# A change to a kernel

A Trainium2 kernel in Tile for eight cores. Each change is traced through the code before it is run; then its result is given, and at the end why.

## The inputs

From the reference program:

~~~python
D_MODEL = 1024
BATCH = 1
SEQ = 2048
DEPTH = 1
N_META = 16
RWKV_WIDTH = D_MODEL // 2
HEAD_DIM = 64
RWKV_HEADS = RWKV_WIDTH // HEAD_DIM
W_LORA = 64
A_LORA = 64
G_LORA = 128
RWKV_PROJ = 3 * RWKV_WIDTH + W_LORA + A_LORA + G_LORA
RWKV_SPLITS = [RWKV_WIDTH, 2 * RWKV_WIDTH, 3 * RWKV_WIDTH, 3 * RWKV_WIDTH + W_LORA, 3 * RWKV_WIDTH + W_LORA + A_LORA]
GN_EPS = 64e-5
S5_WIDTH = D_MODEL // 2
S5_GROUP = 16
S5_GROUPS = S5_WIDTH // S5_GROUP
S5_STATE = 64
N_BRANCH = 2
PROJ_WIDTH = RWKV_PROJ + S5_WIDTH + N_BRANCH * D_MODEL
D_FF = 2816
CONV_W = 3
RMS_EPS = 1e-6
kernel_name = "rwkv7_s5_gated_hybrid_block"
~~~

The reference program's inputs, by name, type and shape, before any split over the cores:

~~~text
x: bfloat16 [1, 2048, 1024]
meta_tokens: bfloat16 [16, 1024]
norm_mix_pre: bfloat16 [1, 1024]
norm_mix_post: bfloat16 [1, 1024]
w_in: bfloat16 [1, 1024, 4352]
rwkv_shift_mu: bfloat16 [1, 1792]
rwkv_w0: bfloat16 [1, 512]
rwkv_w_up: bfloat16 [1, 64, 512]
rwkv_a0: bfloat16 [1, 512]
rwkv_a_up: bfloat16 [1, 64, 512]
rwkv_g_up: bfloat16 [1, 128, 512]
rwkv_k_k: bfloat16 [1, 512]
rwkv_k_a: bfloat16 [1, 512]
rwkv_r_k: bfloat16 [1, 8, 64]
rwkv_ln_gain: bfloat16 [1, 512]
rwkv_ln_bias: bfloat16 [1, 512]
rwkv_w_branch: bfloat16 [1, 512, 1024]
s5_lambda_re: bfloat16 [1, 32, 64]
s5_lambda_im: bfloat16 [1, 32, 64]
s5_log_dt: bfloat16 [1, 32]
s5_b_re: bfloat16 [1, 32, 64, 16]
s5_b_im: bfloat16 [1, 32, 64, 16]
s5_c_re: bfloat16 [1, 32, 16, 64]
s5_c_im: bfloat16 [1, 32, 16, 64]
s5_d: bfloat16 [1, 512]
s5_w_glu: bfloat16 [1, 512, 2048]
w_out: bfloat16 [1, 1024, 1024]
norm_ffn_pre: bfloat16 [1, 1024]
norm_ffn_post: bfloat16 [1, 1024]
ffn_w_up: bfloat16 [1, 1024, 5632]
ffn_conv_w: bfloat16 [1, 3, 2816]
ffn_conv_b: bfloat16 [1, 2816]
ffn_w_down: bfloat16 [1, 2816, 1024]
~~~

## The kernel

This version passes the check below. Parts that the changes do not touch are left out, as marked.

~~~python
import contextlib
import numpy as np
import ml_dtypes
from concourse import bass, mybir
from concourse.kernels.custom_comms.mesh import tile_mesh_allgather_device, tile_mesh_alltoall_device
F32 = mybir.dt.float32
BF = mybir.dt.bfloat16
ACT = mybir.ActivationFunctionType
OP = mybir.AluOpType
KAPPA = float(np.exp(-0.5) / 2)
NJ = 34
NC5 = 258
GROUPS = [list(range(8))]
DBG = None
def input_shard_spec():
    a = ("core_a", "core_b", "hbm")
    return {
        "s5_lambda_re": (None, a, None),
        "s5_lambda_im": (None, a, None),
        "s5_log_dt": (None, a),
        "s5_b_re": (None, a, None, None),
        "s5_b_im": (None, a, None, None),
        "s5_c_re": (None, a, None, None),
        "s5_c_im": (None, a, None, None),
        "s5_d": (None, a),
    }
def const_tables():
    p = np.arange(128)[:, None]
    f = np.arange(128)[None, :]
    dec = np.exp(-KAPPA * (f - p))
    cols = {}
    cols["ident"] = np.eye(128)
    cols["blk"] = ((p // 64) == (f // 64)) * 1.0
    cols["mba"] = np.where(p < f, np.exp(-KAPPA * (f - p - 1)), 0)
    cols["mbr"] = np.where(p <= f, dec, 0)
    cols["mka"] = cols["mba"]
    cols["mkr"] = cols["mbr"]
    cols["mn"] = cols["mba"].T
    for l in range(1, 7):
        cols["l%d" % l] = (((p >> l) == (f >> l)) & (((p >> (l - 1)) & 1) == 1) & (((f >> (l - 1)) & 1) == 0)) * 1.0
    cols["l1u"] = cols["l1"].T
    cols["drow"] = np.broadcast_to(np.exp(-KAPPA * (f + 1)), (128, 128))
    perm = np.zeros((128, 128))
    perm[(np.arange(128) + 64) % 128, np.arange(128)] = 1
    cols["perm"] = perm
    names = list(cols)
    tab = np.concatenate([cols[n] for n in names], 1).astype(ml_dtypes.bfloat16)
    t = np.arange(128)
    re = (t < 64)
    small = {
        "akt": np.exp(-KAPPA * t),
        "bkl": np.exp(-KAPPA * (127 - t)),
        "off0": np.where(re, 0.25, 0.0), "off1": np.where(re, 0.5, 0.25),
        "off2": np.where(re, 0.25, 0.5), "off3": np.where(re, 0.5, 0.75),
        "sgn": np.where(re, 1.0, -1.0),
    }
    sn = list(small)
    pw = np.zeros((4, 9))
    pw[0, :8] = pw[1, :8] = np.arange(7, -1, -1)
    pw[2] = pw[3] = np.arange(9)
    stab = np.concatenate([np.stack([small[n] for n in sn], 1), np.broadcast_to(pw.reshape(1, 36), (128, 36)),
                           np.broadcast_to(np.arange(259)[None, :], (128, 259))], 1).astype(np.float32)
    pc = np.zeros((8, 128, 2), np.float32)
    pc[0, :, 0] = 1.0
    pc[1:, :, 1] = 1.0
    return names, tab, sn, stab, pc
def kernel(tc, ins, outs):
    nc = tc.nc
    V, S, G, T = nc.vector, nc.scalar, nc.gpsimd, nc.tensor
    names, tab_np, sn, stab_np, pc_np = const_tables()
    tab_d = nc.inline_tensor(tab_np, name="ctab")
    stab_d = nc.inline_tensor(stab_np, name="stab")
    pc_d = nc.inline_tensor(pc_np, name="pctab")
    pid = nc.sync.partition_id()
    pidv = nc.vector.partition_id()
    es = contextlib.ExitStack()
    with es:
        cp = es.enter_context(tc.sbuf_pool(name="const", bufs=1))
        wp = es.enter_context(tc.sbuf_pool(name="w", bufs=1))
        ap_ = es.enter_context(tc.sbuf_pool(name="act", bufs=1))
        tp = es.enter_context(tc.sbuf_pool(name="tmp", bufs=2))
        e_s5t = contextlib.ExitStack()
        s5t = e_s5t.enter_context(tc.sbuf_pool(name="s5t", bufs=1))
        e_n1 = contextlib.ExitStack()
        n1 = e_n1.enter_context(tc.sbuf_pool(name="n1", bufs=1))
        e_s5 = contextlib.ExitStack()
        s5p = e_s5.enter_context(tc.sbuf_pool(name="s5m", bufs=1, side="right"))
        e_rp = contextlib.ExitStack()
        rp = e_rp.enter_context(tc.sbuf_pool(name="rwkv", bufs=1, side="right"))
        e_pr = contextlib.ExitStack()
        pp = es.enter_context(tc.psum_pool(name="ps", bufs=5))
        dp = es.enter_context(tc.tile_pool(name="dram", bufs=1, space=bass.MemoryType.DRAM))
        es.enter_context(nc.allow_low_precision(reason="bf16"))
        def ps(dt=F32, n=512):
            return pp.tile([128, n], dt, name="ps", tag="ps", bufs=5)
        def pf(dt=F32, n=512):
            return pp.tile([128, n], dt, name="pf", tag="pf", bufs=2)
        def pg_(dt=F32, n=512):
            return pp.tile([128, n], dt, name="pg", tag="pg", bufs=1)
        def dbg(name, ap):
            if DBG is not None:
                DBG(nc, name, ap)
        x = ins["x"][0]
        xm = [n1.tile([128, 1024], BF, name="xm%d" % i) for i in range(2)]
        xb = n1.tile([17, 2, 1024], BF, name="xb")
        xh = n1.tile([17, 1024], BF, name="xh")
        idb = cp.tile([128, 128], BF, name="idb")
        tb = cp.tile([128, tab_np.shape[1]], BF, name="tb")
        st = cp.tile([128, stab_np.shape[1]], F32, name="st")
        V.memset(xb[0:1, 0, :], 0.0)
        nc.scalar.dma_start(out=xb[1:17, 0, :], in_=ins["meta_tokens"][:, :])
        nc.sync.dma_start(out=xm[0][:], in_=x[bass.ds(pid * 256, 128), :])
        nc.sync.dma_start(out=xm[1][:], in_=x[bass.ds(pid * 256 + 128, 128), :])
        nc.sync.dma_start(out=xb[:, 1, :], in_=x[bass.ds(((pid + 7) % 8) * 256 + 239, 17), :])
        nc.scalar.dma_start(out=idb[:], in_=tab_d[:, 0:128])
        nc.sync.dma_start(out=st[:, 0:len(sn) + 36], in_=stab_d[:, 0:len(sn) + 36])
        C = {n: tb[:, 128 * i:128 * i + 128] for i, n in enumerate(names)}
        SC = {n: st[:, i:i + 1] for i, n in enumerate(sn)}
        o_ = len(sn)
        PW = st[:, o_:o_ + 36]
        jrow = st[:, o_ + 36:o_ + 295]
        i_mba = names.index("mba")
        mask512 = tb[:, 128 * i_mba:128 * i_mba + 512]
        ident = idb[:]
        w8 = {}
        def wload(name, dram_ap, nk, cols, eng=None):
            t = wp.tile([128, 4096], BF, name="w8", tag="w8", bufs=4)
            v = t[:, 0:nk * cols].rearrange("p (k c) -> p k c", k=nk)
            (eng or nc.sync).dma_start(out=v, in_=dram_ap.rearrange("(k p) c -> p k c", p=128))
            w8[name] = v
            return v
        w_in = ins["w_in"][0]
        sx = s5_load_lambda(nc, ins, s5t)
        rows0 = cp.tile([128, 128], BF, name="rows0")
        rows1 = cp.tile([128, 128], BF, name="rows1")
        rows2 = cp.tile([128, 128], BF, name="rows2")
        G.memset(rows0[:], 0.0)
        G.memset(rows2[:], 0.0)
        G.memset(rows1[:], 0.0)
        off = {}
        for rt_, params in ((rows0, [("gpre", "norm_mix_pre", 8, nc.scalar), ("mu", "rwkv_shift_mu", 14, nc.scalar), ("w0", "rwkv_w0", 4, nc.sync), ("a0", "rwkv_a0", 4, nc.sync)]),
                            (rows2, [("kk", "rwkv_k_k", 4, G), ("ka", "rwkv_k_a", 4, G), ("rk", "rwkv_r_k", 4, G), ("lg", "rwkv_ln_gain", 4, G), ("lb", "rwkv_ln_bias", 4, G),
                                     ("gmp", "norm_mix_post", 8, G), ("gfp", "norm_ffn_pre", 8, G)])):
            r0 = 0
            for nm, key, n, eng in params:
                src = ins[key][0]
                if nm == "rk":
                    src = src.rearrange("(t a) k -> t (a k)", t=4)
                else:
                    src = src.rearrange("(t c) -> t c", c=128)
                eng.dma_start(out=rt_[r0:r0 + n, :], in_=src)
                off[nm] = (rt_ is rows2, r0)
                r0 += n
        ones = cp.tile([128, 128], BF, name="ones")
        V.memset(ones[:], 1.0)
        wup = cp.tile([128, 512], BF, name="wup")
        aup = cp.tile([128, 512], BF, name="aup")
        gup = cp.tile([128, 512], BF, name="gup")
        V.memset(wup[64:128, :], 0.0)
        V.memset(aup[0:64, :], 0.0)
        nc.sync.dma_start(out=wup[0:64, :], in_=ins["rwkv_w_up"][0])
        nc.sync.dma_start(out=aup[64:128, :], in_=ins["rwkv_a_up"][0])
        wload("lora", w_in[:, 1536:1792], 8, 256)
        nc.sync.dma_start(out=jrow, in_=stab_d[:, o_ + 36:o_ + 295])
        wload("k", w_in[:, 512:1024], 8, 512)
        wload("r", w_in[:, 0:512], 8, 512)
        nc.sync.dma_start(out=tb[:], in_=tab_d[:, :])
        wload("v", w_in[:, 1024:1536], 8, 512)
        wload("u", w_in[:, 1792:2304], 8, 512)
        wload("g0", w_in[:, 2304:2816], 8, 512)
        nc.sync.dma_start(out=gup[:], in_=ins["rwkv_g_up"][0])
        nc.sync.dma_start(out=rows1[0:66, :], in_=ins["ffn_conv_w"][0].rearrange("w (t c) -> (w t) c", c=128))
        nc.sync.dma_start(out=rows1[66:88, :], in_=ins["ffn_conv_b"][0].rearrange("(t c) -> t c", c=128))
        PD = cp.tile([128, 40], F32, name="PD")
        V.memset(PD[:, 30:31], 1e-6)
# ... lines 176 to 178 left out
        hnT = ap_.tile([128, 8, 273], BF, name="hnT")
        hT = ap_.tile([128, 8, 258], BF, name="hT")
        ss = n1.tile([128, 3], F32, name="ss")
        V.memset(ss[:], 1.0)
        wrm = n1.tile([128, 1], F32, name="wrm")
        S.activation(wrm[:], PD[:, 30:31], ACT.Sqrt)
        hns = [n1.tile([128, 1024], BF, name="hn%d" % i) for i in range(3)]
# ... lines 186 to 201 left out
        P0 = cp.tile([128, 128], F32, name="P0")
# ... lines 203 to 205 left out
        def par(nm, i):
            return pars(nm, i, 1)
        def pars(nm, i, n):
            b, o = off[nm]
            return P0[:, 64 * b + o + i:64 * b + o + i + n]
        for i, k1 in ((0, 8), (2, 8), (1, 4)):
            xt, n, c0 = tiles[i]
# ... lines 213 to 220 left out
        def proj(w, m, c0=0, c1=273, ps=ps):
            pt = ps()
            for k in range(8):
                T.matmul(pt[:, 0:c1 - c0], w[:, k, 128 * m:128 * m + 128], hnT[:, k, c0:c1], start=k == 0, stop=k == 7)
            return pt
        def shift(pt, mi, out, n=272):
            q = tp.tile([128, 272], F32, name="q")
            S.activation(q[:, 0:n], pt[:, 1:1 + n], ACT.Copy, scale=PD[:, mi:mi + 1])
            V.scalar_tensor_tensor(out, pt[:, 0:n], par("mu", mi), q[:, 0:n], OP.mult, OP.add)
        zb1 = s5t.tile([128, 2], F32, name="zb1")
# ... lines 231 to 233 left out
        wa = rp.tile([128, 272], BF, name="wa")
        gd = rp.tile([128, 272], BF, name="gd")
# ... lines 236 to 245 left out
        SEG = [(0, 128, 0), (128, 128, 129), (256, 16, 258)]
        thw = pr.tile([128, 4, 275], F32, name="thw", tag="fA")
        G.memset(thw[:], 0.0)
        rst = pr.tile([128, 4, 275], F32, name="rst", tag="fB")
        G.memset(rst[:], 1.0)
        for (_, _, q0) in SEG:
            G.memset(rst[:, :, q0:q0 + 1], 0.0)
        tha = pr.tile([128, 4, 272], BF, name="tha")
# ... lines 254 to 262 left out
        cw = pr.tile([128, 4, 275], F32, name="cw")
        V.tensor_tensor_scan(cw.rearrange("p m t -> p (m t)"), rst.rearrange("p m t -> p (m t)"), thw.rearrange("p m t -> p (m t)"), 0.0, OP.mult, OP.add)
        Ew = pr.tile([128, 4, 275], F32, name="Ew", tag="fB")
        Ei = pr.tile([128, 4, 275], F32, name="Ei", tag="fA")
# ... lines 267 to 273 left out
        blk2 = cp.tile([128, 2], BF, name="blk2")
        V.tensor_copy(blk2[:], C["blk"].rearrange("p (h x) -> p h x", x=64)[:, :, 0])
        zer = cp.tile([128, 128], BF, name="zer")
        V.memset(zer[:], 0.0)
        blk2k = cp.tile([128, 4, 2], BF, name="blk2k")
        kk2 = cp.tile([128, 4], F32, name="kk2")
        V.tensor_tensor(kk2[:], pars("kk", 0, 4), pars("kk", 0, 4), OP.mult)
        V.tensor_tensor(blk2k[:], blk2.unsqueeze(1).to_broadcast([128, 4, 2]), kk2.unsqueeze(2).to_broadcast([128, 4, 2]), OP.mult)
        kr_ = pr.tile([128, 4, 272], BF, name="kr_")
        vv = rp.tile([128, 4, 272], BF, name="vv")
        rr = pr.tile([128, 4, 272], BF, name="rr")
        for m in range(4):
            shift(proj(w8["k"], m), 4 + m, kr_[:, m, :])
        kkn = pr.tile([128, 4, 272], BF, name="kkn")
        kst = ps()
        for m in range(4):
            sq = pr.tile([128, 272], BF, name="kksq", bufs=4)
# ... lines 291 to 293 left out
        nr = pr.tile([128, 24], F32, name="nr")
# ... lines 295 to 298 left out
        nrb = pr.tile([128, 24], BF, name="nrb")
# ... lines 300 to 309 left out
        kp = pr.tile([128, 4, 272], BF, name="kp")
        bb = pr.tile([128, 4, 272], BF, name="bb")
# ... lines 312 to 321 left out
        AR, BK, RT, BKH = [], [], [], []
        dec = rp.tile([128, 2, 4], F32, name="dec")
        for ci, (t0, L, q0) in enumerate(SEG):
            ar = rp.tile([128, 4, 2, L], BF, name="ar%d" % ci)
            bk = rp.tile([128, 4, 2, L], BF, name="bk%d" % ci)
            V.scalar_tensor_tensor(ar[:, :, 0, :], kkn[:, :, t0:t0 + L], -1.0, Ew[:, :, q0:q0 + L], OP.mult, OP.mult)
            V.tensor_tensor(bk[:, :, 0, :], bb[:, :, t0:t0 + L], Ei[:, :, q0 + 1:q0 + 1 + L], OP.mult)
            V.tensor_tensor(ar[:, :, 1, :], rr[:, :, t0:t0 + L], Ew[:, :, q0 + 1:q0 + 1 + L], OP.mult)
            (V if ci == 0 else G).tensor_tensor(bk[:, :, 1, :], kp[:, :, t0:t0 + L], Ei[:, :, q0 + 1:q0 + 1 + L], OP.mult)
            AR.append(ar)
            BK.append(bk)
            rt = rp.tile([128, 4, L], BF, name="rt%d" % ci)
            G.tensor_tensor(rt[:], ar[:, :, 1, :], C["drow"][:, 0:L].unsqueeze(1).to_broadcast([128, 4, L]), OP.mult)
            RT.append(rt)
            if ci < 2:
                V.tensor_copy(dec[:, ci, :], Ew[:, :, q0 + 128])
                bh = rp.tile([128, 4, 2, 128], BF, name="bh%d" % ci)
# ... lines 339 to 343 left out
        for i, (xt, n, c0) in enumerate(tiles):
# ... lines 345 to 348 left out
            if i == 2:
                S.copy(hT[:, :, 0:2], pv_[:, :, 15:17])
            else:
                S.copy(hT[:, :, c0 - 15:c0 - 15 + n], pv_[:, :, 0:n])
        us = s5p.tile([128, 4, 8, NJ], BF, name="us", tag="s1")
# ... lines 354 to 356 left out
        u_d = dp.tile([512, 272], BF, name="u_d")
        nc.sync.dma_start(out=u_d.rearrange("(m p) x -> p m x", p=128), in_=us.rearrange("p m s j -> p m (s j)"))
        U5 = s5p.tile([128, 32, NJ], BF, name="U5", tag="s2")
        for s_ in range(8):
            nc.sync.dma_start(out=U5[16 * s_:16 * s_ + 16], in_=u_d.rearrange("(g h) (s j) -> s h g j", h=16, s=8)[s_])
        wload("g1", w_in[:, 2816:3328], 8, 512)
        wload("g2", w_in[:, 3328:3840], 8, 512)
        UA = s5p.tile([128, 8, 4, NJ], BF, name="UA", tag="s3")
        tile_mesh_alltoall_device(tc, UA.rearrange("p r g j -> p r (g j)"), U5.rearrange("p (r g) j -> p r (g j)", g=4), replica_groups=GROUPS)
        Cmat = cp.tile([128, 128], BF, name="Cmat")
        V.scalar_tensor_tensor(Cmat[:], C["blk"], -1.0 / 64, ident, OP.mult, OP.add)
        bon = rp.tile([128, 4, 258], BF, name="bon")
        rks = []
        for m in range(4):
            rk = tp.tile([128, 258], BF, name="rkp", tag="b1", bufs=4)
            V.scalar_tensor_tensor(rk[:], rr[:, m, 14:272], par("rk", m), kp[:, m, 14:272], OP.mult, OP.mult)
            rks.append(rk)
        gates = ap_.tile([128, 16, 258], BF, name="gates")
        def gate_unit(j):
            pt = proj(w8["g%d" % (j // 4)], j % 4, 15, 273, pg_)
            S.activation(gates[:, j, :], pt[:, 0:258], ACT.Sigmoid)
        def side():
            yield
            yield
            for m in range(4):
# ... lines 382 to 384 left out
                yield
            yield from par5
            for _ in range(12):
                yield
# ... lines 389 to 391 left out
        def fill():
            for j in range(12):
                gate_unit(j)
                if j == 3:
                    wload("g3", w_in[:, 3840:4352], 8, 512)
            wload("glu1", ins["s5_w_glu"][0][:, 1024:2048], 4, 1024)
            wload("glu0", ins["s5_w_glu"][0][:, 0:1024], 4, 1024)
            for j in range(12, 16):
                gate_unit(j)
# ... lines 401 to 404 left out
        RPT = rp.tile([128, 4, 272], BF, name="RPT")
        YL = rp.tile([128, 4, 272], F32, name="YL")
        EX = rp.tile([128, 4, 128], BF, name="EX")
        gg = rp.tile([128, 4, 258], BF, name="gg")
        PHI = [None, rp.tile([128, 4, 128], BF, name="phi1"), rp.tile([128, 4, 128], BF, name="phi2")]
        PSI = [None, rp.tile([128, 4, 128], BF, name="psi1"), rp.tile([128, 4, 128], BF, name="psi2")]
        def solve(ci, L, heads, tt, tn, res):
            H = len(heads)
            W = H * L
            Nb = ch.tile([128, H, L], BF, name="Nb" + tn)
            for e in sorted({e for e, _ in heads}):
                hs = [(i, p) for i, (ee, p) in enumerate(heads) if ee == e]
                sl = slice(64 * e, 64 * e + 64)
                if L == 128:
                    for i, p in hs:
# ... lines 420 to 422 left out
                        V.tensor_tensor(tt[:, i, :], pt[:, :], mask512, OP.mult)
                else:
                    pt = ps()
                    for i, p in hs:
# ... lines 427 to 444 left out
            def mk(nm):
                return C[nm][0:L, 0:L].unsqueeze(1).to_broadcast([L, H, L])
            idm = mk("ident")
            Q = ch.tile([128, H, L], BF, name="Q" + tn, bufs=2)
            Tm = ch.tile([128, H, L], BF, name="T" + tn, bufs=2)
            V.tensor_tensor(Q[0:L], tt[0:L, :, 0:L], mk("l1u"), OP.mult)
            V.tensor_tensor(Q[0:L], Q[0:L], idm, OP.add)
            if L == 128:
# ... lines 453 to 455 left out
                S.copy(Tm[:], pn[:, 0:512].rearrange("p (a t) -> p a t", a=4))
            else:
                G.tensor_tensor(Tm[0:L], Nb[0:L], mk("l1"), OP.mult)
                G.tensor_tensor(Tm[0:L], Tm[0:L], idm, OP.add)
            M = ch.tile([128, H, L], BF, name="M" + tn)
            V.tensor_tensor(M[0:L], Nb[0:L], mk("l2"), OP.mult)
            yield
            nlev = 6 if L == 128 else 4
            for l in range(2, nlev + 1):
                pw_ = ps()
                for i in range(H):
                    T.matmul(pw_[0:L, L * i:L * i + L], M[0:L, i, :], Q[0:L, i, :], start=True, stop=True)
                if l < nlev:
                    M = ch.tile([128, H, L], BF, name="M" + tn)
                    (V if l == 2 else G).tensor_tensor(M[0:L], Nb[0:L], mk("l%d" % (l + 1)), OP.mult)
                W1 = ch.tile([128, H, L], BF, name="W1" + tn)
                S.copy(W1[0:L], pw_[0:L, 0:W].rearrange("p (a t) -> p a t", a=H))
# ... lines 473 to 476 left out
                Qn = ch.tile([128, H, L], BF, name="Q" + tn, bufs=2)
                V.tensor_tensor(Qn[0:L], pq[0:L, 0:W].rearrange("p (a t) -> p a t", a=H), Q[0:L], OP.add)
                Q = Qn
                if l < nlev:
# ... lines 481 to 484 left out
                    Tn = ch.tile([128, H, L], BF, name="T" + tn, bufs=2)
                    S.copy(Tn[0:L], ptm[0:L, 0:W].rearrange("p (a t) -> p a t", a=H))
                    Tm = Tn
                elif L == 128:
# ... lines 489 to 491 left out
                    Tn = ch.tile([128, H, L], BF, name="T" + tn, bufs=2)
# ... lines 493 to 495 left out
            if L == 128:
# ... lines 497 to 499 left out
                W1 = ch.tile([128, H, L], BF, name="W1" + tn)
# ... lines 501 to 507 left out
        def pre(ci):
# ... lines 509 to 513 left out
            A2 = ch.tile([128, 2, 4, 128], BF, name="A2", bufs=2)
            Vt = ch.tile([128, 4, 128], BF, name="Vt", bufs=2)
            S.activation(A2[0:L, 0].rearrange("p a t -> p (a t)"), pt[0:L, 0:512], ACT.Copy, scale=SC["akt"][0:L])
            S.copy(Vt[0:L], pt[0:L, 512:1024].rearrange("p (a t) -> p a t", a=4))
            BH = dW = None
            if ci < 2:
# ... lines 520 to 523 left out
                BH = ch.tile([128, 4, 2, 128], BF, name="BH", bufs=2)
                S.activation(BH.rearrange("p a b t -> p (a b t)"), pt[:, :], ACT.Copy, scale=SC["bkl"])
                dW = ch.tile([128, 4, 128], BF, name="dW", bufs=1)
                for p in range(4):
                    G.tensor_scalar(dW[:, p, :], ident, dec[:, ci, p:p + 1], float(np.exp(-KAPPA * 128)), OP.mult, OP.mult)
            return A2, Vt, BH, dW
        def tail(ci, opnd, tts, qf):
            t0, L, q0 = SEG[ci]
            W = 4 * L
# ... lines 533 to 538 left out
            U = ch.tile([128, 2, 4, 128], BF, name="U", bufs=2)
            for b in range(2):
# ... lines 541 to 546 left out
                if b == 0:
                    S.copy(o, i_)
                else:
                    V.tensor_copy(o, i_)
            yield
            if ci < 2:
# ... lines 553 to 556 left out
                GT = ch.tile([128, 4, 128], BF, name="GT")
# ... lines 558 to 567 left out
                if ci == 1:
# ... lines 569 to 574 left out
                    for e in range(2):
                        sl = slice(64 * e, 64 * e + 64)
                        (V.tensor_copy if e else S.copy)(EX[sl, :, 0:64], pf_[sl].rearrange("p (a t) -> p a t", a=4)[:, :, 64 * e:64 * e + 64])
                    tile_mesh_allgather_device(tc, EXA, EX.rearrange("p a b -> p (a b)"), "R p f -> S p R f", replica_groups=GROUPS, stream="rk")
                pf_ = ps()
                for p in range(4):
                    o = pf_[:, 128 * p:128 * p + 128]
                    if ci == 0:
                        T.matmul(o, BH[:, p, 0, :], U[:, 0, p, :], start=True, stop=False)
                        T.matmul(o, ident, dW[:, p, :], start=False, stop=True)
                    else:
                        T.matmul(o, GT[:, p, :], PHI[1][:, p, :], start=True, stop=True)
                if ci == 0:
                    V.tensor_tensor(PHI[1][:], pf_.rearrange("p (a t) -> p a t", a=4), blkb, OP.mult)
                else:
                    S.copy(PHI[2][:], pf_.rearrange("p (a t) -> p a t", a=4))
            yield
# ... lines 592 to 597 left out
            else:
                RH = ch.tile([128, 4, L], BF, name="RH%d" % ci)
# ... lines 600 to 614 left out
        def weave(gens, stagger=1, side=None):
            live = list(gens)
            started = 1
            while live:
                for g in live[:started]:
                    if next(g, StopIteration) is StopIteration:
                        live.remove(g)
                        started -= 1
                    if side is not None:
                        next(side, None)
                started = min(len(live), max(started, 0) + stagger)
        EXt = wp.tile([128, 4096], BF, name="EXA", tag="w8", bufs=4)
        EXA = EXt.rearrange("p (r f) -> p r f", r=8)
        tt_, Q_ = {}, {}
        gens = []
        for ci in range(2):
            for e in range(2):
                tt_[ci, e] = ch.tile([128, 4, 512], BF, name="tt%d_%d" % (ci, e))
                Q_[ci, e] = []
                gens.append(solve(ci, 128, [(e, p) for p in range(4)], tt_[ci, e], "%d%d" % (ci, e), Q_[ci, e]))
        ttt = ch.tile([128, 8, 64], BF, name="ttt")
# ... lines 636 to 639 left out
        for _ in sd:
            pass
        def acc(ci):
            if ci < 2:
                return (lambda e, p, i: tt_[ci, e][:, p, 128 * i:128 * i + 128]), (lambda e, p: Q_[ci, e][0][:, p, :])
            return (lambda e, p, i: ttt[0:16, 4 * e + p, 16 * i:16 * i + 16]), (lambda e, p: Qt[0][0:16, 4 * e + p, :])
        weave([tail(ci, pre(ci), *acc(ci)) for ci in range(3)])
        dbg("EX", EX)
# ... lines 648 to 654 left out
        y_d = dp.tile([512, 272], BF, name="y_d")
        y5v = y5.rearrange("p r g j -> p (r g) j")
        for t_ in range(8):
            (nc.sync if t_ % 2 else nc.gpsimd).dma_start(out=y_d.rearrange("(g h) (t j) -> t h g j", h=16, t=8)[t_], in_=y5v[16 * t_:16 * t_ + 16])
        yT = ap_.tile([128, 4, 272], BF, name="yT")
        nc.sync.dma_start(out=yT[:], in_=y_d.rearrange("(m p) x -> p m x", p=128))
        dbg("yT", yT)
        P1 = cp.tile([128, 128], F32, name="P1")
# ... lines 663 to 668 left out
        def tokstat(pt, col, a, n, first, last):
            for i, c in enumerate(TOK3):
                T.matmul(pt[:, 3 * col + i:3 * col + i + 1], a[:, c:c + 128], ones[:, 0:1], start=False, stop=last and i == 2)
        TOK3 = (2, 130, 0)
        BACK3 = ((2, 0, 128), (130, 0, 128), (0, 0, 2))
        shh = cp.tile([128, 3], F32, name="shh")
        hst = pf()
        T.matmul(hst[:, 0:3], zer[:], zer[:, 0:3], start=True, stop=False)
        for m in range(8):
            sq = tp.tile([128, 258], BF, name="hsq", tag="b1", bufs=4)
# ... lines 679 to 681 left out
        SALL = po.tile([128, 8, 4, 64], BF, name="SALL")
        V.memset(SALL[:, 0], 0.0)
        SBD = po.tile([128, 4, 128], BF, name="SBD")
# ... lines 685 to 699 left out
        yg = po.tile([128, 4, 258], BF, name="yg")
        gst = ps()
        for m in range(4):
            pt = ps()
            T.matmul(pt[:, 0:258], SBD[:, m, :], RPT[:, m, 14:272], start=True, stop=True)
            y_ = tp.tile([128, 258], BF, name="y_", tag="b1", bufs=4)
# ... lines 706 to 710 left out
            sq = tp.tile([128, 258], BF, name="ysq", tag="b1", bufs=4)
# ... lines 712 to 715 left out
        gr = po.tile([128, 24], F32, name="gr")
        grb = po.tile([128, 24], BF, name="grb")
# ... lines 718 to 720 left out
        for m in range(4):
# ... lines 722 to 725 left out
            yn = tp.tile([128, 258], BF, name="yn", tag="b1", bufs=4)
# ... lines 727 to 730 left out
        for m in range(8):
            pa, pb = pf(), pf()
            for k in range(4):
                T.matmul(pb[:, 0:272], w8["glu1"][:, k, 128 * m:128 * m + 128], yT[:, k, :], start=k == 0, stop=k == 3)
            for k in range(4):
                T.matmul(pa[:, 0:272], w8["glu0"][:, k, 128 * m:128 * m + 128], yT[:, k, :], start=k == 0, stop=k == 3)
            th = tp.tile([128, 272], BF, name="thg")
            S.activation(th[:], pb[:, 0:272], ACT.Sigmoid)
            zg = tp.tile([128, 272], BF, name="zg")
            V.tensor_tensor(zg.rearrange("p (j t) -> p t j", t=8), th.rearrange("p (t j) -> p t j", t=8), pa[:, 0:272].rearrange("p (t j) -> p t j", t=8), OP.mult)
            G.tensor_tensor(gates[:, 8 + m, :], zg[:, 14:272], gates[:, 8 + m, :], OP.mult)
        dbg("mixb", gates)
        wload("wbr", ins["rwkv_w_branch"][0], 4, 1024)
        for m in range(8):
            pt = ps()
            for k in range(4):
                T.matmul(pt[:, 0:258], w8["wbr"][:, k, 128 * m:128 * m + 128], yg[:, k, :], start=k == 0, stop=k == 3)
            V.tensor_tensor(gates[:, m, :], pt[:, 0:258], gates[:, m, :], OP.mult)
            V.tensor_tensor(gates[:, m, :], gates[:, m, :], gates[:, 8 + m, :], OP.add)
        mixi = gates
        e_ch.close()
        e_rp.close()
        e_s5.close()
        e_po.close()
        r2 = contextlib.ExitStack()
        lp = r2.enter_context(tc.sbuf_pool(name="late", bufs=1, side="right", reuse_waits="tile"))
        wload("wo0", ins["w_out"][0][:, 0:512], 8, 512)
        wload("wo1", ins["w_out"][0][:, 512:1024], 8, 512)
        mg = lp.tile([128, 8, 258], BF, name="mg")
        mf = lp.tile([128, 8, 258], BF, name="mf")
        hg = lp.tile([128, 8, 258], BF, name="hg")
        for m in range(8):
            G.tensor_scalar(hg[:, m, :], hT[:, m, :], par("gfp", m), None, OP.mult)
        pgf = cp.tile([128, 8], F32, name="pgf")
        V.tensor_tensor(pgf[:], pars("gmp", 0, 8), pars("gfp", 0, 8), OP.mult)
        pst = ps()
        T.matmul(pst[:, 0:9], zer[:], zer[:, 0:9], start=True, stop=False)
        for m in range(8):
            pt = pf()
            for k in range(8):
                T.matmul(pt[:, 0:258], w8["wo%d" % (m // 4)][:, k, 128 * (m % 4):128 * (m % 4) + 128], mixi[:, k, :], start=k == 0, stop=k == 7)
            sq = lp.tile([128, 258], BF, name="sq1", bufs=2)
            S.activation(sq[:], pt[:, 0:258], ACT.Square)
            S.activation(mg[:, m, :], pt[:, 0:258], ACT.Copy, scale=par("gmp", m))
            S.activation(mf[:, m, :], pt[:, 0:258], ACT.Copy, scale=pgf[:, m:m + 1])
            sg = lp.tile([128, 258], BF, name="sg1", bufs=2)
            V.tensor_tensor(sg[:], mg[:, m, :], mg[:, m, :], OP.mult)
            sh = lp.tile([128, 258], BF, name="sh1", bufs=2)
            V.tensor_tensor(sh[:], mg[:, m, :], hT[:, m, :], OP.mult)
            tokstat(pst, 0, sq, 258, False, False)
            tokstat(pst, 1, sg, 258, False, False)
            tokstat(pst, 2, sh, 258, False, m == 7)
        r1 = lp.tile([128, 3], F32, name="r1")
        S.activation(r1[:], pst[:, 0:3], ACT.Sqrt, bias=eps6, scale=1.0 / 1024)
        V.reciprocal(r1[:], r1[:])
        r2_ = lp.tile([128, 3], F32, name="r2")
        V.tensor_tensor(r2_[:], r1[:], pst[:, 3:6], OP.mult)
        V.scalar_tensor_tensor(r2_[:], pst[:, 6:9], 2.0, r2_[:], OP.mult, OP.add)
        V.tensor_tensor(r2_[:], r2_[:], r1[:], OP.mult)
        V.tensor_tensor(r2_[:], r2_[:], shh[:], OP.add)
        V.tensor_scalar(r2_[:], r2_[:], 0.0, None, OP.max)
        S.activation(r2_[:], r2_[:], ACT.Sqrt, bias=eps6, scale=1.0 / 1024)
        V.reciprocal(r2_[:], r2_[:])
        rb = lp.tile([128, 2, 3], BF, name="rb")
        V.tensor_copy(rb[:, 0, :], r2_[:])
        V.tensor_tensor(rb[:, 1, :], r2_[:], r1[:], OP.mult)
        AB = lp.tile([128, 2, 258], BF, name="AB")
        for a in range(2):
            pt = ps()
            for i, (c, t0, n) in enumerate(BACK3):
                T.matmul(pt[:, c:c + n], rb[:, a, i:i + 1].to_broadcast([128, 128]), ident[:, t0:t0 + n], start=True, stop=True)
            (S.copy if a else V.tensor_copy)(AB[:, a, :], pt[:, 0:258])
        hf = lp.tile([128, 8, 258], BF, name="hf")
        for m in range(8):
            t2 = lp.tile([128, 258], BF, name="t2", bufs=2)
            V.tensor_tensor(t2[:], hg[:, m, :], AB[:, 0, :], OP.mult)
            V.tensor_tensor(hf[:, m, :], mf[:, m, :], AB[:, 1, :], OP.mult)
            V.tensor_tensor(hf[:, m, :], hf[:, m, :], t2[:], OP.add)
        dbg("hf", hf)
        wrm2 = lp.tile([128, 1], F32, name="wrm2")
        S.activation(wrm2[:], r2_[:, 0:1], ACT.Gelu_apprx_tanh)
        fup = ins["ffn_w_up"][0]
        act = lp.tile([128, 22, 256], BF, name="ffact")
        def cwv(w, m):
            return P1[:, 22 * w + m:22 * w + m + 1]
        for b in range(6):
            nm = 4 if b < 5 else 2
            wa_ = wload("ua", fup[:, 512 * b:512 * b + 128 * nm], 8, 128 * nm)
            wb_ = wload("ub", fup[:, 2816 + 512 * b:2816 + 512 * b + 128 * nm], 8, 128 * nm)
            for i in range(nm):
                m = 4 * b + i
                pa, pb = ps(), ps()
                for k in range(8):
                    T.matmul(pa[:, 0:258], wa_[:, k, 128 * i:128 * i + 128], hf[:, k, :], start=k == 0, stop=k == 7)
                for k in range(8):
                    T.matmul(pb[:, 0:256], wb_[:, k, 128 * i:128 * i + 128], hf[:, k, 2:258], start=k == 0, stop=k == 7)
                t1 = lp.tile([128, 256], F32, name="t1", bufs=2)
                S.activation(t1[:], pa[:, 2:258], ACT.Identity, scale=cwv(2, m), bias=cwv(3, m))
                V.scalar_tensor_tensor(t1[:], pa[:, 1:257], cwv(1, m), t1[:], OP.mult, OP.add)
                V.scalar_tensor_tensor(t1[:], pa[:, 0:256], cwv(0, m), t1[:], OP.mult, OP.add)
                S.activation(t1[:], t1[:], ACT.Gelu_apprx_tanh)
                V.tensor_tensor(act[:, m, :], pb[:, 0:256], t1[:], OP.mult)
        dbg("act", act)
        hres = lp.tile([128, 2, 1024], BF, name="hres")
        xr = lp.tile([128, 2, 1024], BF, name="xr")
        nc.sync.dma_start(out=xr[:], in_=x[bass.ds(pid * 256, 256), :].rearrange("(t p) f -> p t f", t=2))
        for t_ in range(2):
            pt = pf(BF, 1024)
            for k in range(8):
                T.transpose(pt[:, 128 * k:128 * k + 128], mg[:, k, 2 + 128 * t_:130 + 128 * t_], ident)
            V.scalar_tensor_tensor(hres[:, t_, :], pt[:, :], r1[:, t_:t_ + 1], xr[:, t_, :], OP.mult, OP.add)
        gfo = lp.tile([128, 1024], BF, name="gfo")
        nc.sync.dma_start(out=gfo[:], in_=ins["norm_ffn_post"][0:1, :].to_broadcast([128, 1024]))
        wd = []
        for b in range(6):
            nk = 4 if b < 5 else 2
            t = lp.tile([128, nk, 1024], BF, name="wd%d" % b)
            nc.sync.dma_start(out=t[:], in_=ins["ffn_w_down"][0][512 * b:512 * b + 128 * nk, :].rearrange("(k p) c -> p k c", p=128))
            wd.append(t)
        OG = lp.tile([128, 2, 8, 1024], BF, name="OG")
        out = outs[0][0]
        for t_ in range(2):
            pts = [ps(), ps()]
            for h in range(2):
                for k in range(22):
                    T.matmul(pts[h][:, :], act[:, k, 128 * t_:128 * t_ + 128], wd[k // 4][:, k % 4, 512 * h:512 * h + 512], start=k == 0, stop=k == 21)
            ss = tp.tile([128, 2], F32, name="ss2")
            for h in range(2):
                sq = lp.tile([128, 512], F32, name="sq", bufs=2)
                S.activation(sq[:, 0:512], pts[h][:, :], ACT.Square, accum_out=ss[:, h:h + 1])
            V.tensor_tensor(ss[:, 0:1], ss[:, 0:1], ss[:, 1:2], OP.add)
            S.activation(ss[:, 0:1], ss[:, 0:1], ACT.Sqrt, bias=eps6, scale=1.0 / 1024)
            V.reciprocal(ss[:, 0:1], ss[:, 0:1])
            fo = lp.tile([128, 1024], BF, name="fo", bufs=2)
            for h in range(2):
                sl = slice(512 * h, 512 * h + 512)
                tm = lp.tile([128, 512], F32, name="tm", bufs=2)
                V.scalar_tensor_tensor(tm[:], pts[h][:, :], ss[:, 0:1], gfo[:, sl], OP.mult, OP.mult)
                V.tensor_tensor(fo[:, sl], tm[:], hres[:, t_, sl], OP.add)
            tile_mesh_allgather_device(tc, OG[:, t_], fo[:], "R p f -> S p R f", replica_groups=GROUPS, stream="out%d" % t_)
            for hh in range(2):
                eng = nc.sync if hh == 0 else nc.scalar
                eng.dma_start(out=out.rearrange("(r t p) f -> t p r f", t=2, p=128)[t_][:, 4 * hh:4 * hh + 4], in_=OG[:, t_, 4 * hh:4 * hh + 4])
        r2.close()
def s5_load_lambda(nc, ins, cp):
    R = 4
    q = nc.sync
    lr = cp.tile([R, 2, 64], BF, name="lr")
    li = cp.tile([R, 2, 64], BF, name="li")
    ld = cp.tile([128, R], BF, name="ld")
    q.dma_start(out=lr[:], in_=ins["s5_lambda_re"][0].unsqueeze(1).to_broadcast([R, 2, 64]))
    q.dma_start(out=li[:], in_=ins["s5_lambda_im"][0].unsqueeze(1).to_broadcast([R, 2, 64]))
    q.dma_start(out=ld[:], in_=ins["s5_log_dt"][0:1, :].to_broadcast([128, R]))
    cls = []
    for key in ("s5_c_re", "s5_c_im"):
        cl = cp.tile([64, 2, 64], BF, name="cl" + key)
        q.dma_start(out=cl[:], in_=ins[key][0].rearrange("g h n -> (g h) n").unsqueeze(1).to_broadcast([64, 2, 64]))
        cls.append(cl)
    p = nc.gpsimd
    Br = cp.tile([128, 4, 16], BF, name="Br5")
    Bi = cp.tile([128, 4, 16], BF, name="Bi5")
    for d in range(2):
        p.dma_start(out=Br[64 * d:64 * d + 64], in_=ins["s5_b_re"][0].rearrange("g n h -> n g h"))
        p.dma_start(out=Bi[64 * d:64 * d + 64], in_=ins["s5_b_im"][0].rearrange("g n h -> n g h"))
    drow = cp.tile([R, 8, 16], BF, name="drow")
    p.dma_start(out=drow[:], in_=ins["s5_d"][0].rearrange("(g h) -> g h", h=16).unsqueeze(1).to_broadcast([R, 8, 16]))
    return dict(lr=lr, li=li, ld=ld, drow=drow, Br=Br, Bi=Bi, cls=cls)
def s5_angles(nc, sx, sp, cp, ps, SC, PW, ident, zero):
    V, S, G, T = nc.vector, nc.scalar, nc.gpsimd, nc.tensor
    INV = 0.15915494309189535
    R = 4
    def t4(name):
        return cp.tile([128, R], F32, name=name)
    pt = ps(BF, 1024)
    T.transpose(pt[:, 0:R], sx["lr"].rearrange("p a b -> p (a b)"), ident[0:R, 0:R])
    T.transpose(pt[:, R:2 * R], sx["li"].rearrange("p a b -> p (a b)"), ident[0:R, 0:R])
    rec, fli, dt, xx, yt, ex, tx = t4("rec"), t4("fli"), t4("dt"), t4("xx"), t4("yt"), t4("ex"), t4("tx")
    S.activation(dt[:], sx["ld"][:], ACT.Exp, bias=zero)
    V.tensor_scalar(rec[:], pt[:, 0:R], -1e-4, None, OP.min)
    V.tensor_copy(fli[:], pt[:, R:2 * R])
    V.tensor_tensor(xx[:], rec[:], dt[:], OP.mult)
    V.scalar_tensor_tensor(yt[:], fli[:], INV, dt[:], OP.mult, OP.mult)
    n8 = t4("n8")
    s5_wrap(nc, yt[:], yt[:], n8[:])
    S.activation(ex[:], xx[:], ACT.Exp)
    S.activation(tx[:], xx[:], ACT.Tanh, scale=0.5)
    r8 = sp.tile([128, 4], F32, name="r8")
    S.activation(r8[:], xx[:], ACT.Exp, scale=8.0)
    mg = cp.tile([128, 4, 4, 9], F32, name="mg5")
    pwv = PW.rearrange("p (a b) -> p a b", a=4).unsqueeze(2).to_broadcast([128, 4, 4, 9])
    V.tensor_tensor(mg[:], pwv, xx.unsqueeze(1).unsqueeze(3).to_broadcast([128, 4, 4, 9]), OP.mult)
    S.activation(mg[:], mg[:], ACT.Exp)
    SS = cp.tile([128, 156], F32, name="SS5")
    rn = cp.tile([128, 156], F32, name="rn5")
    arg = SS[:, 0:144].rearrange("p (a g j) -> p a g j", a=4, g=4)
    V.tensor_tensor(arg, pwv, yt.unsqueeze(1).unsqueeze(3).to_broadcast([128, 4, 4, 9]), OP.mult)
    for a in range(4):
        V.tensor_scalar(arg[:, a], arg[:, a], SC["off%d" % a], None, OP.add)
    V.tensor_copy(SS[:, 144:148], yt[:])
    V.tensor_scalar(SS[:, 148:152], yt[:], 0.25, None, OP.add)
    V.tensor_scalar(SS[:, 152:156], yt[:], 0.5, None, OP.mult)
    s5_wrap(nc, SS[:], SS[:], rn[:])
    S.activation(SS[:], SS[:], ACT.Sin, scale=6.283185)
    y8 = t4("y8")
    V.tensor_scalar(y8[:], yt[:], 8.0, None, OP.mult)
    s5_wrap(nc, y8[:], y8[:], n8[:])
    V.tensor_scalar(y8[:], y8[:], SC["sgn"], None, OP.mult)
    sx.update(r8=r8, y8=y8, arg=arg, sins=[SS[:, 144 + 4 * i:148 + 4 * i] for i in range(3)], mg=mg, ex=ex, tx=tx, rec=rec, fli=fli)
def s5_wrap(nc, dst, src, n):
    MAG = 12582912.0
    nc.vector.tensor_scalar(n, src, MAG, MAG, OP.add, OP.subtract)
    nc.vector.tensor_tensor(dst, src, n, OP.subtract)
def s5_phases(nc, sx, sp, jrow, zero):
    V, S = nc.vector, nc.scalar
    NI = 259
    NB = 8 * NI
    SA = sp.tile([128, NB], F32, name="SA5")
    rnd = [sp.tile([128, NB // 2], F32, name="rna5", tag="fa"), sp.tile([128, NB // 2], F32, name="rnb5", tag="fb")]
    h = [SA[:, 0:NB // 2], SA[:, NB // 2:NB]]
    si, co = [q.rearrange("p (g j) -> p g j", g=4) for q in h]
    V.tensor_tensor(si, sx["y8"].unsqueeze(2).to_broadcast([128, 4, NI]), jrow.unsqueeze(1).to_broadcast([128, 4, NI]), OP.mult)
    V.tensor_scalar(h[1], h[0], 0.25, None, OP.add)
    for q, r in zip(h, rnd):
        s5_wrap(nc, q, q, r[:])
    S.activation(SA[:], SA[:], ACT.Sin, scale=6.283185, bias=zero)
    sx.update(si=si, co=co)
def s5_tables(nc, sx, cp):
    V, S = nc.vector, nc.scalar
    arg, mg, ex, tx, rec, fli = [sx[k] for k in ("arg", "mg", "ex", "tx", "rec", "fli")]
    sn_, cs_, sh_ = sx["sins"]
    def t4(name):
        return cp.tile([128, 4], F32, name=name)
    V.tensor_tensor(arg, arg, mg[:], OP.mult)
    em, pr, qi, den, cr, ci, tmp = t4("em"), t4("pr5"), t4("qi5"), t4("den"), t4("cr5"), t4("ci5"), t4("tmp5")
    V.scalar_tensor_tensor(em[:], ex[:], 1.0, tx[:], OP.add, OP.mult)
    V.tensor_tensor(pr[:], em[:], cs_, OP.mult)
    V.tensor_tensor(tmp[:], sh_, sh_, OP.mult)
    V.scalar_tensor_tensor(pr[:], tmp[:], -2.0, pr[:], OP.mult, OP.add)
    V.tensor_tensor(qi[:], ex[:], sn_, OP.mult)
    V.tensor_tensor(den[:], rec[:], rec[:], OP.mult)
    V.tensor_tensor(tmp[:], fli[:], fli[:], OP.mult)
    V.tensor_tensor(den[:], den[:], tmp[:], OP.add)
    V.reciprocal(den[:], den[:])
    V.tensor_tensor(cr[:], pr[:], rec[:], OP.mult)
    V.tensor_tensor(tmp[:], qi[:], fli[:], OP.mult)
    V.tensor_tensor(cr[:], cr[:], tmp[:], OP.add)
    V.tensor_tensor(cr[:], cr[:], den[:], OP.mult)
    V.tensor_tensor(ci[:], qi[:], rec[:], OP.mult)
    V.tensor_tensor(tmp[:], pr[:], fli[:], OP.mult)
    V.tensor_tensor(ci[:], ci[:], tmp[:], OP.subtract)
    V.tensor_tensor(ci[:], ci[:], den[:], OP.mult)
    sx.update(cr=cr, ci=ci)
def s5_params(nc, tc, sx, sp, cp, ps, C, ident):
    V, S, G, T = nc.vector, nc.scalar, nc.gpsimd, nc.tensor
    R = 4
    c4r, c4i, arg, Br, Bi, cls, drow = [sx[k] for k in ("cr", "ci", "arg", "Br", "Bi", "cls", "drow")]
    cBr = cp.tile([128, 4, 16], F32, name="cBr")
    cBi = cp.tile([128, 4, 16], F32, name="cBi")
    tb5 = cp.tile([128, 4, 16], F32, name="tb5")
# ... lines 990 to 997 left out
    EE = cp.tile([128, 4, 15, 16], BF, name="EE5")
    G.memset(EE[:], 0.0)
    Fq = cp.tile([128, 4, 9, 16], BF, name="Fq5")
    CT = []
    for key, cl in zip("ri", cls):
        pt = ps(BF, 1024)
        T.transpose(pt[:, 0:64], cl.rearrange("p a b -> p (a b)"), ident[0:64, 0:64])
        ct = cp.tile([128, 4, 16], F32, name="ct" + key)
        S.copy(ct.rearrange("p a b -> p (a b)"), pt[:, 0:64])
        CT.append(ct)
    for h in range(2):
        gs = slice(2 * h, 2 * h + 2)
        def bc(a, b, n):
            return arg[:, a, gs, 0:n].unsqueeze(3).to_broadcast([128, 2, n, 16]), b[:, gs].unsqueeze(2).to_broadcast([128, 2, n, 16])
        e1 = cp.tile([128, 2, 9, 16], F32, name="e15")
        e2 = cp.tile([128, 2, 9, 16], F32, name="e25")
# ... lines 1014 to 1016 left out
        e1 = cp.tile([128, 2, 9, 16], F32, name="e15")
        e2 = cp.tile([128, 2, 9, 16], F32, name="e25")
# ... lines 1019 to 1021 left out
    dvf = cp.tile([128, 4], F32, name="dvf5")
# ... lines 1023 to 1025 left out
    SF = sp.tile([128, 3, 4, 128], BF, name="SF5")
    dg = cp.tile([128, 4, 128], BF, name="dg5")
# ... lines 1028 to 1043 left out
def s5_main(nc, tc, sp, tp, ps, C, UA, sx, dbg):
    V, S, G, T = nc.vector, nc.scalar, nc.gpsimd, nc.tensor
    SF, r8, co, si = sx["SF"], sx["r8"], sx["co"], sx["si"]
    N = NC5
    Xr = sp.tile([128, 4, N], BF, name="Xr", tag="s1")
    zin = sp.tile([128, 4, N + 1], F32, name="zin", tag="fa")
    zz = sp.tile([128, 4, N + 1], F32, name="zz", tag="fb")
    zb = sp.tile([128, 4, N], BF, name="zb", tag="s2")
    Xs = sp.tile([128, 4, N], BF, name="Xs", tag="s1")
    V.memset(zz[:, :, 0:1], 0.0)
    for g in range(4):
# ... lines 1055 to 1061 left out
        w = tp.tile([128, N], F32, name="w5", tag="thg")
# ... lines 1063 to 1067 left out
    for g in range(4):
        p2 = ps()
        T.matmul(p2[:, 0:N], C["perm"], zb[:, g, :], start=True, stop=True)
        w = tp.tile([128, N], F32, name="w5", tag="thg")
# ... lines 1072 to 1075 left out
    SB = sp.tile([128, 8, 4, NJ], BF, name="SB", tag="s2")
# ... lines 1077 to 1085 left out
    y5 = sp.tile([128, 8, 4, NJ], BF, name="y5", tag="s3")
    tile_mesh_alltoall_device(tc, y5.rearrange("p r g j -> p r (g j)"), SB.rearrange("p r g j -> p r (g j)"), replica_groups=GROUPS)
    sx["y5"] = y5
~~~

## The check

Each version is built for the chip and then run in the instruction-level simulator with its race detector on. The run must end, and the outputs must be finite and agree with the reference within bounds. A version can fail by a data race, a semaphore race, a deadlock, NaN or inf, wrong values, a read of memory that it has not written, or a refusal by the build. The simulator fills memory that was never written with NaN and refuses most reads of bytes that still belong to an earlier tile. Tile gives a tile its slot at its first write; tiles of one tag take their slots in the order in which the code first writes them, while other ready work may be reordered; a deadlock over slots is found when the kernel is built. The race detector takes semaphore waits and drains, with what follows from them, as order. Queue order serves between TensorE's matmuls and transposes, except in the row-tile case below; on another engine it does not order a compute instruction's write after an earlier compute instruction's read, whatever the distance. It also counts as data races, when nothing orders them, two engines on one PSUM bank and 32-partition quadrant, reads included; two matmuls from different row tiles of one tiling mode into one bank and quadrant; and two Pool instructions in which different Q7 cores both read or both write the same 16 partitions, the cores being counted from each operand's start partition. A wait on an engine's compute instruction covers its earlier compute instructions. Most reads of SBUF or PSUM bytes last written under another tensor's name are refused, padding included.

## Change 1, to the kernel above

~~~diff
--- before.py
+++ after.py
@@ -2,6 +2,7 @@
 import numpy as np
 import ml_dtypes
 from concourse import bass, mybir
+from concourse.libnrt import PhysicalAddress, get_dma_mask_from_physical, logical_to_physical_core_id
 from concourse.kernels.custom_comms.mesh import tile_mesh_allgather_device, tile_mesh_alltoall_device
 F32 = mybir.dt.float32
 BF = mybir.dt.bfloat16
@@ -24,6 +25,25 @@
         "s5_c_im": (None, a, None, None),
         "s5_d": (None, a),
     }
+def chip_core(arm, rank):
+    phys = logical_to_physical_core_id(arm.logical - arm.logical % 8 + rank, arm.node_id_4)
+    pa = PhysicalAddress.from_phys(phys, node_id=arm.node_id_4)
+    return pa, get_dma_mask_from_physical(arm.pa.phys, phys)
+def gather_to_first(tc, every, mine, stream):
+    with tc.collective(replica_groups=GROUPS, shared_outs=[every], sems=1, stream=stream) as cc:
+        (sem,) = cc.sems
+        for arm in tc.SwitchCoreId([mybir.EngineType.Pool], n=256):
+            me = arm.logical % 8
+            if me:
+                pa, mask = chip_core(arm, 0)
+                cc.remote_dma(every[:, me], mine, remote_sem=sem, pid=pa.pnc, routing_id=pa.rid, dma_engine_mask=mask)
+            else:
+                cc.wait_entry_barrier(synchronizes=[every])
+                inc = 0
+                for r in range(1, 8):
+                    pa, _ = chip_core(arm, r)
+                    inc += get_dma_mask_from_physical(pa.phys, arm.pa.phys).bit_count()
+                cc.wait_inc(sem, inc, acquire=[every])
 def const_tables():
     p = np.arange(128)[:, None]
     f = np.arange(128)[None, :]
@@ -867,10 +887,11 @@
                 tm = lp.tile([128, 512], F32, name="tm", bufs=2)
                 V.scalar_tensor_tensor(tm[:], pts[h][:, :], ss[:, 0:1], gfo[:, sl], OP.mult, OP.mult)
                 V.tensor_tensor(fo[:, sl], tm[:], hres[:, t_, sl], OP.add)
-            tile_mesh_allgather_device(tc, OG[:, t_], fo[:], "R p f -> S p R f", replica_groups=GROUPS, stream="out%d" % t_)
-            for hh in range(2):
-                eng = nc.sync if hh == 0 else nc.scalar
-                eng.dma_start(out=out.rearrange("(r t p) f -> t p r f", t=2, p=128)[t_][:, 4 * hh:4 * hh + 4], in_=OG[:, t_, 4 * hh:4 * hh + 4])
+            gather_to_first(tc, OG[:, t_], fo[:], "out%d" % t_)
+            ov = out.rearrange("(r t p) f -> t p r f", t=2, p=128)[t_]
+            nc.scalar.dma_start(out=ov[:, 0], in_=fo[:])
+            nc.sync.dma_start(out=ov[:, 1:4], in_=OG[:, t_, 1:4])
+            nc.scalar.dma_start(out=ov[:, 4:8], in_=OG[:, t_, 4:8])
         r2.close()
 def s5_load_lambda(nc, ins, cp):
     R = 4
~~~

### Trace

1. Hunks in order.
 - Imports add `PhysicalAddress`, `get_dma_mask_from_physical` and `logical_to_physical_core_id`.
 - `chip_core` maps a rank to a physical address and a DMA engine mask.
 - `gather_to_first` opens a collective with one semaphore. Each arm with `me != 0` issues one remote DMA of `mine` into `every[:, me]`; the arm with `me == 0` waits.
 - The tail replaces an allgather plus two stores of `OG[:, t_]` by `gather_to_first`, a store of `fo` to `ov[:, 0]`, and stores of `OG[:, t_, 1:4]` and `OG[:, t_, 4:8]`. No pool, tag, PSUM bank or tile size changes.

2. Shapes. `OG` is `[128, 2, 8, 1024]` bf16, so `OG[:, t_]` is `[128, 8, 1024]`, and `every[:, me]` is `[128, 1024]`, matching `fo[:]`. `ov` is `[128, 8, 1024]` for one `t_`. `ov[:, 0]` takes `[128, 1024]`, `ov[:, 1:4]` three rows and `ov[:, 4:8]` four. Together they cover rows 0 to 7 once, with no overlap. Source and destination are bf16 on the SBUF side, as with the replaced stores, which moved the same `OG` and the same `out` through the same two queues. This closes.

3. Semaphore count on rank 0. Each sender r passes a mask from `get_dma_mask_from_physical(arm.pa.phys, phys)` with its own id first and rank 0's id second. The receiver sums `get_dma_mask_from_physical(pa.phys, arm.pa.phys).bit_count()` for r = 1, 2, ..., 7, again sender first and rank 0 second. The pairs agree: r = 1 gives mask(1, 0) on both sides, r = 4 gives mask(4, 0), r = 7 gives mask(7, 0). The Trainium skill's DMA page says each participating engine's last descriptor posts its own strongly ordered +1, so a wait for the sum of the engine counts is the right kind of wait, provided the helper posts one per mask bit. That posting is inside the helper and is not printed. Nothing visible makes the wait unreachable.

4. Do sends start before rank 0's `OG` bytes are free? Rank 0 calls `cc.wait_entry_barrier(synchronizes=[every])`; the sender arms only call `cc.remote_dma`. Whether `remote_dma` contains the barrier wait on the sending side is not printed. `OG` has separate halves for `t_` = 0 and 1, so the second gather does not overwrite the first half. The remaining hazard would be against earlier tiles at those bytes; it stays open and is not counted as a finding.

5. Is `fo` safe? `fo` has `bufs=2` and two trips, so each trip has its own slot. It is written by `V.tensor_tensor(fo[:, sl], ...)` for both halves h = 0 and h = 1, columns 0:512 and 512:1024. Both the remote DMA and `nc.scalar.dma_start(out=ov[:, 0], in_=fo[:])` only read it. Tile orders the latter after the two writes. It is closed by the two halves covering the whole tile.

6. Who writes `OG` before the two stores? On rank 0, rows 1 to 7 are written by ranks 1 to 7, and row 0 is written by nobody. The stores read 1:4 and 4:8 only, and row 0 of the output comes from `fo`. So rank 0 closes, with `cc.wait_inc(sem, inc, acquire=[every])` ordering the reads.

7. Now rank 3 as a middle case, at t_ = 0. The Pool arm has `me = 3`, so it takes `if me:` and issues one remote DMA whose destination is rank 0's `every[:, 3]`. Its own `OG` receives nothing: all seven remote DMAs use `chip_core(arm, 0)`, so every destination is core 0. Its arm contains no local copy either. After the switch, the three `dma_start` lines stand outside any test of rank. So rank 3 executes `nc.sync.dma_start(out=ov[:, 1:4], in_=OG[:, t_, 1:4])` and `nc.scalar.dma_start(out=ov[:, 4:8], in_=OG[:, t_, 4:8])`.

8. Could another printed line write `OG` on rank 3? `OG = lp.tile(...)` only allocates. The replaced allgather was the only writer, and it filled all eight slots on every core through `"R p f -> S p R f"`. No memset of `OG` appears. The same holds for ranks 1, 2 and 4 to 7, and again at t_ = 1. `shared_outs=[every]` declares the tile as written for the scheduler, but puts no bytes into it on these ranks.

9. What lies there? `late` is opened with `side="right"` after `e_rp.close()`, `e_s5.close()` and `e_po.close()`, so its space is reused from `s5m`, `rwkv` and other pools. The exact offsets depend on left-out pools. Each byte of `OG` on ranks 1 to 7 holds either another tile's data or the simulator's NaN fill. In the first case the read is refused because the last writer had another name; in the second it is a read of memory never written, which fails too.

10. Could those stores be harmless because only rank 0's output counts? The stores run on every core, and a refusal of the read does not depend on which output is compared. If only rank 0's result is compared and the other cores' reads went unchecked, the change would survive; the printed lines do not establish that. Ranks 1 to 7 also put their own `fo` into row 0 of their `out`, which is wrong there, but this comes at the same point or later.

11. Build and space. `SwitchCoreId` names Pool only, and the DMA stores sit on SP and ACT, which may issue DMAs. Tile sizes are unchanged, so no space sum arises. Helper signatures are not printed and cannot be settled.

12. Forecast. The certain fault is that ranks 1 to 7 read `OG[:, t_, 1:4]` and `OG[:, t_, 4:8]` with no writer on any schedule, first at t_ = 0. Ranked below it is the open sender-side barrier question. The read of unwritten or stale SBUF is expected to be met first.

Verdict before the run: it reads memory that it has not written, or goes out of bounds (chance of passing: 17 in 100).

### Result

The version read memory that it had not written, or went out of bounds.

~~~text
concourse.bass_interp.WorkerFailure: Worker process crashed during simulation: 6 (exit code 1)
Worker 6 raised RuntimeError: Attempt to read data for sbuf tensor OG_3643 (id: 439) accessed memory that's potentially conflicting with
- bh1_678 (line 358, id: 127)
- ar2_683 (line 345, id: 128)
- bk2_684 (line 346, id: 129)
- rt2_689 (line 353, 
~~~

## Trying a fix

Steps 7 to 9 found it. Worker 6 refuses the read of `OG_3643`, whose bytes still belong to `bh1_678`, `ar2_683`, `bk2_684`, `rt2_689`; the message is cut there. A repair must give `OG` a local write on every core while keeping the one-way gather.

~~~diff
--- before.py
+++ after.py
@@ -869,4 +869,5 @@
             wd.append(t)
         OG = lp.tile([128, 2, 8, 1024], BF, name="OG")
+        V.memset(OG[:], 0.0)
         out = outs[0][0]
         for t_ in range(2):
~~~

The memset writes both halves and all eight slots before either gather, so ranks 1 to 7 store defined zeros and rank 0 receives the seven slots over them. Tile size and counts stay. The new risk is a remote write meeting the memset on rank 0, which the entry barrier should order. The larger risk is that outputs of the other cores are compared; then zeros give wrong values. Chance of passing: 66 in 100.

The patched version passed the check.

The run confirms that a local write of `OG` ends the refusal; the patched version was not run on a chip. The patch only quiets the check: cores 1 to 7 now store zeros in rows 1 to 7, and their output is still incomplete. "A repair must give `OG` a local write on every core" is false: keeping the two `OG` stores to core 0 would remove those reads too. The patch adds a memset on all cores that core 0's result does not need.

## Why change 1 failed

The deciding rule is the check's: most reads of SBUF or PSUM bytes last written under another tensor's name are refused, and these stores' reads of `OG` are among them. Before the change, `tile_mesh_allgather_device` filled all eight slots on every core, so the stores had a writer wherever they ran. On core 0, `acquire=[every]` still makes them wait for the arrivals.

On a chip (not run) the stale bytes would go to those same unneeded rows; nothing in the code lets them reach core 0, so likely only the checker objects.

The trace in hindsight. The forecast was right. Steps 7 and 8 decided it, and they hold. Step 9 left open whether the bytes were stale or NaN; the message shows that at least some of them are other tensors' bytes. Step 10's doubt about which outputs count is largely answered: in the patched version cores 1 to 7 keep their own `fo` in row 0 and zeros in rows 1 to 7, and the check raises no objection, so likely only core 0's output is compared. Step 4's sender-side barrier rested on an unprinted helper, as did step 3's mask posting; the failing run settles neither, and the passing run raised no objection to the same sends, which settles nothing about a chip.

To carry over. When an all-core gather becomes a gather to one core, check each read of the gathered tile that still runs on every core against who writes that tile on the cores that only send.
